# A change to a kernel

A Trainium2 kernel in Tile. Each change is traced through the code before it is run; then its result is given, and at the end why.

## The inputs

From the reference program:

~~~python
D_MODEL = 1024
BATCH = 1
SEQ = 2048
DEPTH = 1
CHUNK = 64
D_MIX = D_MODEL
D_A = D_MIX // 2
D_B = D_MIX - D_A
A_HEADS = 4
A_BLOCK = 128
A_HEAD_DIM = D_A // A_HEADS
B_HEADS = 4
B_DK = D_B // 2
B_DV = D_B
B_HEAD_K = B_DK // B_HEADS
B_HEAD_V = B_DV // B_HEADS
B_GATE_RANK = 16
B_GATE_TAU = 16.0
D_FF = 4 * D_MODEL
D_IN = 2 * D_A + 2 * B_DK + 2 * B_DV + B_GATE_RANK
EPS = 1e-6
kernel_name = "hybrid_gmlp_gla_sqrelu_sandwich"
_drawn_inputs = setup_inputs
def setup_inputs(seed: int = 0) -> dict:
    key = jax.random.key(seed)
    ks = jax.random.split(key, 20)
    n = jax.random.normal
    def gain(k, d):
        return 1.0 + 0.05 * n(k, (DEPTH, d), jnp.float32)
    return {
        "x": n(ks[0], (BATCH, SEQ, D_MODEL), jnp.float32),
        "pre_mix_g": gain(ks[1], D_MODEL),
        "w_in": n(ks[2], (DEPTH, D_MODEL, D_IN), jnp.float32) * D_MODEL ** -0.5,
        "gmlp_ln_g": gain(ks[3], D_A),
        "gmlp_ln_b": 0.02 * n(ks[4], (DEPTH, D_A), jnp.float32),
        "gmlp_ws": n(ks[5], (DEPTH, A_HEADS, A_BLOCK, A_BLOCK), jnp.float32) * A_BLOCK ** -0.5,
        "gmlp_bs": 1.0 + 0.1 * n(ks[6], (DEPTH, A_HEADS, A_BLOCK), jnp.float32),
        "gmlp_out_g": gain(ks[7], D_A),
        "gla_gate_w": n(ks[8], (DEPTH, B_GATE_RANK, B_DK), jnp.float32) * B_GATE_RANK ** -0.5,
        "gla_gate_b": 0.5 * n(ks[9], (DEPTH, B_DK), jnp.float32),
        "gla_out_g": gain(ks[10], B_DV),
        "w_out": n(ks[11], (DEPTH, D_MIX, D_MODEL), jnp.float32) * D_MIX ** -0.5,
        "post_mix_g": gain(ks[12], D_MODEL),
        "pre_ff_g": gain(ks[13], D_MODEL),
        "w_ff1": n(ks[14], (DEPTH, D_MODEL, D_FF), jnp.float32) * D_MODEL ** -0.5,
        "w_ff2": n(ks[15], (DEPTH, D_FF, D_MODEL), jnp.float32) * D_FF ** -0.5,
        "post_ff_g": gain(ks[16], D_MODEL),
    }
def setup_inputs(seed=0):
    import zlib
    import numpy as np
    out = dict(_drawn_inputs(seed))
    spreads = {}
    factors = {'gmlp_ln_g': 10.357,
     'gmlp_ln_b': 25.083,
     'gla_out_g': 2.869,
     'gmlp_bs': 3.854,
     'gmlp_out_g': 2.971}
    for name, (base, spread) in spreads.items():
        noise = np.random.default_rng([zlib.crc32(name.encode()), seed]).standard_normal(out[name].shape)
        drawn = base * np.exp(spread * noise) if base else spread * noise
        out[name] = __import__('jax').numpy.asarray(drawn.astype(out[name].dtype))
    for name, factor in factors.items():
        out[name] = (out[name] * factor).astype(out[name].dtype)
    return out
~~~

## The kernel

This version passes the check below. Parts that the changes do not touch are left out, as marked.

~~~python
from contextlib import ExitStack
import numpy as np
import concourse.bass as bass
import concourse.tile as tile
from concourse import mybir
from concourse._compat import with_exitstack
F32 = mybir.dt.float32
F32R = mybir.dt.float32r
U32 = mybir.dt.uint32
AF = mybir.ActivationFunctionType
ALU = mybir.AluOpType
PSUM = bass.MemoryType.PSUM
DRAM = bass.MemoryType.DRAM
P = 128
D = 1024
S = 2048
KT = D // P
DFF = 4 * D
EPS = 1e-6
TB = 512
NB = S // TB
TPB = TB // P
NT = S // P
NBIG = 36
# ... lines 25 to 36 stand in the diff
    "k": [(1280, 256)],
    "g": [(2048, 512)],
    "v": [(512, 512)],
    "u": [(0, 512)],
}
class Jobs:
    def __init__(self):
        self.queue = []
        self.active = []
        self.now = 0
    def add(self, *jobs):
        self.queue.extend(jobs)
    def step(self):
        for j, (fn, most) in enumerate(self.queue):
            if len(self.active) >= 4:
                break
            if sum(x[0] == most for x in self.active) < most:
                self.active.append([most, fn(), 0])
                self.queue.pop(j)
                break
        for x in self.active:
            if x[2] <= self.now:
                wait = next(x[1], None)
                if wait is None:
                    self.active.remove(x)
                else:
                    x[2] = self.now + wait
                return True
        return False
    def tick(self, steps=1):
        self.now += 1
        for _ in range(steps):
            self.step()
    def drain(self):
        while self.queue or self.active:
            if not self.step():
                self.now += 1
@with_exitstack
def trunk(
    ctx: ExitStack, tc, x, xt, pre_mix_g, w_in, ln_g, ln_b, wst, bst, out_g, gate_w, gate_b,
    w_out, post_mix_g, pre_ff_g, w1, w2, post_ff_g, tri, sel, mask, ident_in, out,
):
    nc = tc.nc
    v, a, pe, pool, dma = nc.vector, nc.scalar, nc.tensor, nc.gpsimd, nc.sync
    ctx.enter_context(tc.manual_schedule(engines={mybir.EngineType.PE}))
    cst = ctx.enter_context(tc.tile_pool(name="cst", bufs=1))
# ... lines 83 to 94 stand in the diff
    dma.dma_start(gpre, pre_mix_g)
    ident = cst.tile([P, P], F32, name="ident")
    outg = cst.tile([P, KT], F32, name="outg")
    fgt = cst.tile([P, KT], F32, name="fgt")
    def slot(name, dt=F32, tag="big"):
        return big.tile([P, 512], dt, name=name, tag=tag, bufs=4 if tag == "four" else NBIG)
    def split_lo(out_lo, src, hi):
        v.tensor_tensor(out_lo, src, hi.bitcast(F32), ALU.subtract)
    def mm3(ps, ahi, alo, bhi, blo, start, stop):
        pe.matmul(ps, ahi, blo, start=start, stop=False)
        pe.matmul(ps, ahi, bhi, start=False, stop=False)
        pe.matmul(ps, alo, bhi, start=False, stop=stop)
    def bank(name, tag="mx"):
        return ps.tile([P, 512], F32, name=name, tag=tag)
    def rsqrt(small, ss, n, scale, name):
        r = small.tile([P, n], F32, name=f"rs_{name}", tag="rs", bufs=6)
        v.tensor_scalar(r, ss, scale, EPS, ALU.mult, ALU.add)
        pool.tensor_tensor(r, r, mhalf[:, :n], ALU.pow)
        return r
    lng = mix.tile([P, 512], F32, name="lng")
    lnb = mix.tile([P, 512], F32, name="lnb")
    gw = mix.tile([16, 256], F32, name="gw")
    gb = mix.tile([P, 256], F32, name="gb")
    wt = mix.tile([P, 512], F32, name="wt")
    bs = mix.tile([P, 4], F32, name="bs")
    msk = mix.tile([P, P], U32, name="msk")
    trif = mix.tile([P, 260], F32, name="trif")
    trir = mix.tile([P, 260], F32R, name="trir")
    stm = [mix.tile([P, 512], F32, name=f"stm{i}") for i in range(2)]
    qtm = [mix.tile([P, 512], F32, name=f"qtm{i}") for i in range(2)]
    pg = wp.tile([P, D], F32, name="pg", tag="pg")
    def consts():
        dma.dma_start(ident, ident_in)
        dma.dma_start(gw, gate_w)
        dma.dma_start(gb, gate_b.partition_broadcast(P))
        dma.dma_start(msk, mask)
        dma.dma_start(trif[:, 0:256], tri)
        dma.dma_start(trif[:, 256:258], sel)
        dma.dma_start(lng, ln_g.partition_broadcast(P))
        dma.dma_start(lnb, ln_b.partition_broadcast(P))
        dma.dma_start(wt, wst)
        dma.dma_start(bs, bst)
        dma.dma_start(outg, out_g)
        dma.dma_start(fgt, pre_ff_g)
        dma.dma_start(pg, post_mix_g.partition_broadcast(P))
        v.tensor_copy(trir[:, 0:258], trif[:, 0:258])
        v.memset(wt.rearrange("p (h i) -> p h i", h=4)[64:P, :, 0:64], 0.0)
        for s in stm + qtm:
            v.memset(s, 0.0)
    def stage(name):
        return wp.tile([P, 512], F32, name=name, tag="ws", bufs=NS)
    loads = {}
    def load_y(b, k):
        xs = stage(f"xt_{b}_{k}")
        dma.dma_start(xs, xt[k * P:(k + 1) * P, b * TB:(b + 1) * TB])
        hi, lo = slot(f"yh_{b}_{k}", F32R), slot(f"yl_{b}_{k}", F32R)
        a.activation(hi, xs, AF.Copy, scale=gpre[:, k:k + 1])
        v.scalar_tensor_tensor(lo, xs, gpre[:, k:k + 1], hi.bitcast(F32), ALU.mult, ALU.subtract)
        return hi, lo
    def load_w(name, src, cols, k, gain=None):
        st = stage(f"ws_{name}_{k}")
        at = 0
        for c0, c in cols:
# ... lines 158 to 165 stand in the diff
            split_lo(lo, st, hi)
        else:
            a.activation(hi, st, AF.Copy, scale=gain)
            v.scalar_tensor_tensor(lo, st, gain, hi.bitcast(F32), ALU.mult, ALU.subtract)
        return hi, lo
    def product(name, ks, lhs, rhs, evac, steps=1, before=None):
        pss = None
        for k in ks:
            if before:
                before(k)
            wh, wl = rhs(k)
            lh = [lhs(k, t) for t in range(TPB)]
            if pss is None:
                pss = [bank(f"pp_{name}_{t}", "mm") for t in range(TPB)]
            for t in range(TPB):
                mm3(pss[t][:, :wh.shape[-1]], *lh[t], wh, wl, k == ks[0], k == ks[-1])
            if k == ks[-1]:
                for t in range(TPB):
                    evac(t, pss[t][:, :wh.shape[-1]])
            jobs.tick(steps)
    def stats_x(b):
        ss = mix.tile([P, 2, TPB], F32, name=f"ssx{b}", tag="ssx", bufs=2)
        for t in range(TPB):
            for hf in range(2):
                xr = stage(f"xr_{b}_{t}_{hf}")
                i = b * TPB + t
                dma.dma_start(xr, x[i * P:(i + 1) * P, hf * 512:(hf + 1) * 512])
                a.activation(xr, xr, AF.Square, accum_out=ss[:, hf, t:t + 1])
                if (t, hf) != (TPB - 1, 1):
                    yield
        s1, s2 = ss[:, 0, :], ss[:, 1, :]
        v.tensor_tensor(s1, s1, s2, ALU.add)
        r = mix.tile([P, TPB], F32, name=f"rx{b}", tag="rx", bufs=2)
        v.tensor_scalar(r, s1, 1.0 / D, EPS, ALU.mult, ALU.add)
        pool.tensor_tensor(r, r, mhalf[:, :TPB], ALU.pow)
        rx[b] = r
    jobs = Jobs()
    rx = {}
    ys = {}
    z = {}
    ab = {}
    state = None
    def put(i, src, part):
        pt = bank(f"pt{i}_{part}")
        for k in range(4):
            pe.transpose(pt[:, k * P:(k + 1) * P], src[:, k * P:(k + 1) * P], ident)
        hi, lo = slot(f"abh{i}_{part}", F32R), slot(f"abl{i}_{part}", F32R)
        a.copy(hi, pt)
        split_lo(lo, pt, hi)
        ab[i, part] = (hi, lo)
    table = None
    def lookup(out_, in_, func, **kw):
        nonlocal table
        both = func in (AF.Exp, AF.Ln)
        pre = None
        if both and table != "ln":
            pre = tc.keep_in_program_order(a.preload_act_table_set("natural_log_exp_and_others"))
        r = a.activation(out_, in_, func, **kw)
        if pre is not None:
            tc.keep_in_program_order(r)
        if func != AF.Copy:
            table = "ln" if both else func
    def gla(i):
        nonlocal state
        qlr, kk, vb, sg = z.pop(("q", i)), z.pop(("k", i)), z.pop(("vb", i)), z.pop(("g", i))
        p0 = bank(f"lt{i}")
        pe.transpose(p0[0:16, 0:P], qlr[:, 256:272], ident)
        lrt = mix.tile([16, P], F32, name=f"lrt{i}", tag="lrt", bufs=2)
        v.tensor_copy(lrt, p0[0:16, 0:P])
        yield 1
        p1 = bank(f"gt{i}")
        pe.matmul(p1[:, 0:256], lrt, gw, start=True, stop=True)
        xs = mix.tile([P, 256], F32, name=f"xs{i}", tag="xs", bufs=2)
        v.tensor_tensor(xs, p1[:, 0:256], gb, ALU.add)
        e = mix.tile([P, 256], F32, name=f"e{i}", tag="e", bufs=2)
        a.activation(e, xs, AF.Abs)
        lookup(e, e, AF.Exp, scale=-1.0)
        lookup(e, e, AF.Ln, bias=1.0)
        v.scalar_tensor_tensor(xs, xs, 0.0, e, ALU.min, ALU.subtract)
        lah = mix.tile([P, 256], F32R, name=f"lah{i}", tag="lah", bufs=2)
        lal = mix.tile([P, 256], F32R, name=f"lal{i}", tag="lal", bufs=2)
        v.tensor_copy(lah, xs)
        split_lo(lal, xs, lah)
        yield 3
        p2 = bank(f"cm{i}")
        for n, m in ((0, 0), (256, P)):
            pe.matmul(p2[:, n:n + 256], trir[:, m:m + P], lal, start=True, stop=False)
            pe.matmul(p2[:, n:n + 256], trir[:, m:m + P], lah, start=False, stop=True)
        p3 = bank(f"dc{i}")
        for hf in range(2):
            sl = slice(hf * P, (hf + 1) * P)
            pe.matmul(p3[:, 2 * hf:2 * hf + 2], lal[:, sl], trir[:, 256:258], start=True, stop=False)
            pe.matmul(p3[:, 2 * hf:2 * hf + 2], lah[:, sl], trir[:, 256:258], start=False, stop=True)
# ... lines 259 to 262 left out
        lookup(e1, p2[:, 0:256], AF.Exp)
        lookup(e2, p2[:, 0:256], AF.Exp, scale=-1.0)
        lookup(e3, p2[:, 256:512], AF.Exp)
# ... lines 266 to 269 left out
        v.scalar_tensor_tensor(qe, qlr[:, 0:256], 0.125, e1, ALU.mult, ALU.mult)
        v.tensor_tensor(ke, kk, e2, ALU.mult)
        pool.tensor_tensor(kd, kk, e3, ALU.mult)
        yield 2
        p4 = bank(f"qk{i}")
# ... lines 275 to 278 left out
        a.copy(kt, p4[:, 256:512])
# ... lines 280 to 282 left out
        a.copy(qv[0:64, :, 0, :], pv[0:64])
        v.tensor_copy(qv[64:P, :, 1, :], pv[64:P])
        yield 1
        p5 = bank(f"sc{i}")
        for hf in range(2):
            sl = slice(hf * 256, (hf + 1) * 256)
            pe.matmul(p5[:, sl], kt[:, hf * P:(hf + 1) * P], qt[:, sl], start=True, stop=True)
        sm = stm[i % 2]
        v.copy_predicated(
            sm.rearrange("p (h i) -> p h i", h=4), msk.unsqueeze(1).broadcast_to([P, 4, P]),
            p5.rearrange("p (h i) -> p h i", h=4),
        )
        before = state
        if before is not None:
            sp = mix.tile([P, 256], F32, name=f"sp{i}", tag="sp", bufs=2)
            for hf in range(2):
                v.tensor_scalar(sp[:, hf * P:(hf + 1) * P], before[:, hf * P:(hf + 1) * P],
                                dec[:, 2 * hf:2 * hf + 1], None, ALU.mult)
        if i < NT - 1:
            p7 = bank(f"up{i}")
# ... lines 303 to 306 left out
            state = mix.tile([P, 256], F32, name=f"st{i}", tag="st", bufs=2)
            for hf in range(2):
                sl = slice(hf * P, (hf + 1) * P)
                if before is None:
                    v.tensor_copy(state[:, sl], p7[:, sl])
                else:
                    v.scalar_tensor_tensor(state[:, sl], before[:, sl], dec[:, 2 * hf + 1:2 * hf + 2],
                                           p7[:, sl], ALU.mult, ALU.add)
        yield 2
        p6 = bank(f"o{i}")
        for h in range(4):
            hs, hf = slice(h * P, (h + 1) * P), h // 2
            pe.matmul(p6[:, hs], sm[:, hs], vb[:, hs], start=True, stop=before is None)
            if before is not None:
                pe.matmul(p6[:, hs], qt[:, hs], sp[:, hf * P:(hf + 1) * P], start=False, stop=True)
        ss = mix.tile([P, 4], F32, name=f"sso{i}", tag="sso", bufs=2)
        for h in range(4):
            a.activation(jk(i, h), p6[:, h * P:(h + 1) * P], AF.Square,
                         accum_out=ss[:, h:h + 1])
        r = rsqrt(mix, ss, 4, 1.0 / P, f"o{i}")
        for h in range(4):
            hs = slice(h * P, (h + 1) * P)
            v.scalar_tensor_tensor(sg[:, hs], p6[:, hs], r[:, h:h + 1], sg[:, hs], ALU.mult, ALU.mult)
        yield 2
        put(i, sg, 1)
    def jk(i, h):
        return mix.tile([P, P], F32, name=f"jo{i}_{h}", tag="jo", bufs=1)
    def spatial(i):
        vv = z["v", i]
        st = mix.tile([P, 6], F32, name=f"bn{i}", tag="bn", bufs=2)
        v.bn_stats(st, vv)
        mv = mix.tile([P, 2], F32, name=f"mv{i}", tag="mv", bufs=2)
        v.bn_aggr(mv, st)
        r = rsqrt(mix, mv[:, 1:2], 1, 1.0, f"v{i}")
        v.scalar_tensor_tensor(vv, vv, mv[:, 0:1], lng, ALU.subtract, ALU.mult)
        v.scalar_tensor_tensor(vv, vv, r, lnb, ALU.mult, ALU.add)
        yield 2
        p0 = bank(f"mixd{i}")
        for h in range(4):
            hs = slice(h * P, (h + 1) * P)
            pe.matmul(p0[:, hs], wt[:, hs], vv[:, hs], start=True, stop=True)
        v.tensor_tensor(
            vv.rearrange("p (h c) -> p h c", h=4), p0.rearrange("p (h c) -> p h c", h=4),
            bs.unsqueeze(2).broadcast_to([P, 4, P]), ALU.add,
        )
        ab[i, 3] = True
    def gate(i):
        u, vv = z.pop(("u", i)), z.pop(("v", i))
        v.tensor_tensor(u, u, vv, ALU.mult)
        ss = mix.tile([P, 1], F32, name=f"ssa{i}", tag="ssa", bufs=2)
        a.activation(vv, u, AF.Square, accum_out=ss)
        r = rsqrt(mix, ss, 1, 1.0 / 512, f"a{i}")
        v.tensor_scalar(u, u, r, None, ALU.mult)
        yield 2
        put(i, u, 0)
    def finish(b, part):
        while b >= 0 and any((i, part) not in ab for i in range(b * TPB, (b + 1) * TPB)):
            if not jobs.step():
                jobs.now += 1
    mm_out = {}
    def out_evac(b, hf):
        def go(t, pst):
            i = b * TPB + t
            if hf == 0:
                h = wp.tile([P, D], F32, name=f"h{i}", tag="h", bufs=4)
                ss = wp.tile([P, 2], F32, name=f"ssm{i}", tag="ssm", bufs=5)
                mm_out[i] = (h, ss)
            h, ss = mm_out[i]
            cs = slice(hf * 512, (hf + 1) * 512)
            a.activation(h[:, cs], pst, AF.Square, accum_out=ss[:, hf:hf + 1])
            v.tensor_tensor(h[:, cs], pst, pg[:, cs], ALU.mult)
        return go
    def hpost(i):
        b, t = i // TPB, i % TPB
        h, ss = mm_out.pop(i)
        po_, tag, n = (f, "acc", 2) if i in (NT - 4, NT - 3) else (wp, "xr", 4)
        xr = po_.tile([P, D], F32, name=f"xq{i}", tag=tag, bufs=n)
        with tc.issue_after(loads[f"{min(b + 1, NB - 1)}_k"]):
            dma.dma_start(xr, x[i * P:(i + 1) * P, :])
        v.tensor_tensor(ss[:, 0:1], ss[:, 0:1], ss[:, 1:2], ALU.add)
        r = rsqrt(wp, ss[:, 0:1], 1, 1.0 / D, f"m{i}")
        v.scalar_tensor_tensor(h, h, r, xr, ALU.mult, ALU.add)
        dma.dma_start(h_d[i], h)
        a.activation(xr, h, AF.Square, accum_out=ss[:, 1:2])
        r = rsqrt(wp, ss[:, 1:2], 1, 1.0 / D, f"h{i}")
        a.activation(xr, h, AF.Copy, scale=r)
        yield LATER if i >= NT - 2 else 3
        for hf in range(2):
            pt = bank(f"ht{i}_{hf}")
            for k in range(4):
                c = hf * 512 + k * P
                pe.transpose(pt[:, k * P:(k + 1) * P], xr[:, c:c + P], ident)
            hs = wp.tile([P, 512], F32, name=f"hts{i}_{hf}", tag="hts", bufs=2)
            v.tensor_tensor(
                hs.rearrange("p (k t) -> p k t", k=4), pt.rearrange("p (k t) -> p k t", k=4),
                fgt[:, hf * 4:hf * 4 + 4].unsqueeze(2).broadcast_to([P, 4, P]), ALU.mult,
            )
            dma.dma_start(ht_d[b][:, hf * 4:hf * 4 + 4, t * P:(t + 1) * P],
                          hs.rearrange("p (k t) -> p k t", k=4))
            if hf == 0:
                yield 1
        ab[i, 2] = True
    def row(t):
        return slice(t * P, (t + 1) * P)
    def out_proj(b, steps=2):
        def before(hf, k):
            if k == 0:
                finish(b, 0)
            if k == 3:
                finish(b - 1, 2)
        for hf in range(2):
            product(
                f"o{b}_{hf}", [4, 5, 6, 7, 0, 1, 2, 3],
                lambda k, t: tuple(z_[:, row(k % 4)] for z_ in ab[b * TPB + t, k // 4]),
                lambda k: load_w(f"o{b}_{hf}", w_out, [(hf * 512, 512)], k, outg[:, k:k + 1]),
                out_evac(b, hf), steps, lambda k: before(hf, k),
            )
    def y(b):
        def part(k, t):
            if (b, k) not in ys:
                ys[b, k] = load_y(b, k)
            return tuple(z_[:, row(t)] for z_ in ys[b, k])
        return part
    def keep(b, key, func):
        def go(t, pst):
            i = b * TPB + t
            if key in "qk":
                zt = mix.tile([P, pst.shape[-1]], F32, name=f"z{key}_{i}", tag=f"z{key}", bufs=4)
            else:
                zt = slot(f"z{key}_{i}", tag="four" if key == "g" else "big")
            if func is None:
                v.tensor_scalar(zt, pst, rx[b][:, t:t + 1], None, ALU.mult)
            else:
                lookup(zt, pst, func, scale=rx[b][:, t:t + 1])
            z[key, i] = zt
        return go
    def group(b, g, func, before=None):
        product(f"{b}_{g}", range(KT), y(b), lambda k: load_w(f"{b}_{g}", w_in, GROUPS[g], k),
                keep(b, g, func), 2, before)
    for b in range(NB):
        tiles = range(b * TPB, (b + 1) * TPB)
        if b == 0:
            stats = stats_x(0)
            def before_g(k):
                if k >= 4:
                    next(stats, None)
                    next(stats, None)
            group(b, "g", AF.Silu, before_g)
        group(b, "vb", AF.Copy)
        if b == 0:
            with tc.issue_after(loads["0_vb"]):
                consts()
        group(b, "q", None)
        group(b, "k", None)
        if b > 0:
            group(b, "g", AF.Silu, lambda k: finish(b - 1, 1) if k == KT - 1 else None)
        jobs.add(*((lambda i=i: gla(i), 2) for i in tiles))
        if b > 0:
            out_proj(b - 1)
            jobs.add(*((lambda i=i - TPB: hpost(i), 3) for i in tiles))
        group(b, "v", AF.Gelu_apprx_tanh)
        jobs.add(*((lambda i=i: spatial(i), 4) for i in tiles))
        if b < NB - 1:
            stats = stats_x(b + 1)
            def before_u(k):
                next(stats, None)
                if k > 0:
                    ys[b + 1, k - 1] = load_y(b + 1, k - 1)
            group(b, "u", AF.Gelu_apprx_tanh, before_u)
            ys[b + 1, KT - 1] = load_y(b + 1, KT - 1)
        else:
            group(b, "u", AF.Gelu_apprx_tanh)
        finish(b, 3)
        jobs.add(*((lambda i=i: gate(i), 4) for i in tiles))
# ... lines 481 to 678 stand in the diff
    mid = 64
    tri = np.zeros((P, 256), np.float32)
    tri[:, :P] = np.where((i >= mid) & (j >= mid) & (j <= i), 1 / tau, 0) - np.where(
        (i < mid) & (j > i) & (j < mid), 1 / tau, 0
    )
    tri[:, P:] = np.where(j > i, 1 / tau, 0)
    sel = np.zeros((P, 2), np.float32)
    sel[:mid, 0] = 1 / tau
    sel[:, 1] = 1 / tau
    mask = (j <= i).astype(np.uint32)
    return tri, sel, mask, np.eye(P, dtype=np.float32)
def kernel(x, pre_mix_g, w_in, gmlp_ln_g, gmlp_ln_b, gmlp_ws, gmlp_bs, gmlp_out_g, gla_gate_w, gla_gate_b,
           gla_out_g, w_out, post_mix_g, pre_ff_g, w_ff1, w_ff2, post_ff_g):
    import concourse.bacc as bacc
    from concourse.bass_utils import run_bass_kernel_spmd
    def c(z):
        return np.ascontiguousarray(z)
    x2 = c(np.asarray(x)[0])
    tri, sel, mask, ident = _constants()
    ins = {
        "x": x2,
        "xt": c(x2.T),
        "pre_mix_g": c(np.asarray(pre_mix_g)[0].reshape(KT, P).T),
        "w_in": c(np.asarray(w_in)[0]),
        "ln_g": c(np.asarray(gmlp_ln_g)[0]),
        "ln_b": c(np.asarray(gmlp_ln_b)[0]),
        "wst": c(np.asarray(gmlp_ws)[0].transpose(2, 0, 1).reshape(P, 512)),
        "bst": c(np.asarray(gmlp_bs)[0].T),
        "out_g": c(np.concatenate([np.asarray(gmlp_out_g)[0], np.asarray(gla_out_g)[0]]).reshape(KT, P).T),
        "gate_w": c(np.asarray(gla_gate_w)[0]),
        "gate_b": c(np.asarray(gla_gate_b)[0]),
        "w_out": c(np.asarray(w_out)[0]),
        "post_mix_g": c(np.asarray(post_mix_g)[0]),
        "pre_ff_g": c(np.asarray(pre_ff_g)[0].reshape(KT, P).T),
        "w1": c(np.asarray(w_ff1)[0].reshape(KT, P, DFF // P, P).transpose(2, 1, 0, 3).reshape(DFF // P, P, D)),
        "w2": c(np.asarray(w_ff2)[0]),
        "post_ff_g": c(np.asarray(post_ff_g)[0]),
        "tri": tri,
        "sel": sel,
        "mask": mask,
        "ident": ident,
    }
    nc = bacc.Bacc("TRN2", target_bir_lowering=False, num_devices=1)
    aps = [nc.dram_tensor(f"in_{n}", z.shape, mybir.dt.from_np(z.dtype), kind="ExternalInput").ap()
           for n, z in ins.items()]
    out = nc.dram_tensor("out_0", (S, D), F32, kind="ExternalOutput").ap()
    with tile.TileContext(nc) as tc:
        trunk(tc, *aps, out)
    r = run_bass_kernel_spmd(nc, [{f"in_{n}": z for n, z in ins.items()}], core_ids=[0])
    return r.results[0]["out_0"].reshape(1, S, D)
~~~

## The check

Each version is built for the chip and then run in the instruction-level simulator with its race detector on. The run must end, and the outputs must be finite and agree with the reference within bounds. A version can fail by a data race, a semaphore race, a deadlock, NaN or inf, wrong values, a read of memory that it has not written, or a refusal by the build. The simulator fills memory that was never written with NaN and refuses most reads of bytes that still belong to an earlier tile. Tile gives a tile its slot at its first write; tiles of one tag take their slots in the order in which the code first writes them, while other ready work may be reordered; a deadlock over slots is found when the kernel is built.

## Change 1, to the kernel above

~~~diff
--- before.py
+++ after.py
@@ -25,12 +25,14 @@
 NW = 6
 NS = 5
 NQ = 16
-PASSES = [(0, 640), (640, 768), (1408, 640)]
-HM = 384
-DELAY = 3
-LASTV = 1
-AT = (0, 2)
+RP = 1024
+NP = S // RP
+H = RP // 2
+NPAIR = H // P
+NC = NQ // 2
+NSP = 36
 LATER = 6
+WINO = (("a11", "b11"), ("a12", "b21"), ("s2", "t2"), ("s3", "t3"), ("a22", "t4"), ("s1", "t1"), ("s4", "b22"))
 GROUPS = {
     "vb": [(1536, 512)],
     "q": [(1024, 256), (2560, 16)],
@@ -83,12 +85,16 @@
     dram = ctx.enter_context(tc.tile_pool(name="dram", bufs=1, space=DRAM))
     ps = ctx.enter_context(tc.tile_pool(name="ps", bufs=4, space=PSUM))
     wp = ctx.enter_context(tc.tile_pool(name="wp", bufs=1, reuse_waits="tile"))
+    wqp = ctx.enter_context(ExitStack())
+    wq = wqp.enter_context(tc.tile_pool(name="wq", bufs=1, side="right", reuse_waits="tile"))
     bigp = ctx.enter_context(ExitStack())
     big = bigp.enter_context(tc.tile_pool(name="big", bufs=1, reuse_waits="tile"))
     mixp = ctx.enter_context(ExitStack())
     mix = mixp.enter_context(tc.tile_pool(name="mix", bufs=1, side="right", reuse_waits="tile"))
     h_d = [dram.tile([P, D], F32, name=f"h_d{i}") for i in range(NT)]
     ht_d = [dram.tile([P, KT, TB], F32, name=f"ht_d{b}") for b in range(NB)]
+    f_d = [[dram.tile([P, 2, D], F32, name=f"f_d{p}_{q}") for q in range(NQ)] for p in range(NP)]
+    t_d = [{key: dram.tile([P, 2, 2, 512], F32, name=f"t_d{c}_{key}") for _, key in WINO} for c in range(NC)]
     mhalf = cst.tile([P, 4], F32, name="mhalf")
     v.memset(mhalf, -0.5)
     gpre = cst.tile([P, KT], F32, name="gpre")
@@ -158,8 +164,8 @@
             last = dma.dma_start(st[:, at:at + c], src[k * P:(k + 1) * P, c0:c0 + c])
             at += c
         loads[name] = last.ins
-        hi = wp.tile([P, 512], F32R, name=f"wh_{name}_{k}", tag="wh", bufs=NW)
-        lo = wp.tile([P, 512], F32R, name=f"wl_{name}_{k}", tag="wl", bufs=NW)
+        hi = wq.tile([P, 512], F32R, name=f"wh_{name}_{k}", tag="wh", bufs=NW)
+        lo = wq.tile([P, 512], F32R, name=f"wl_{name}_{k}", tag="wl", bufs=NW)
         hi, lo, st = hi[:, :at], lo[:, :at], st[:, :at]
         if gain is None:
             a.copy(hi, st)
@@ -481,198 +487,257 @@
     out_proj(NB - 1, 4)
     mixp.close()
     bigp.close()
-    f = ctx.enter_context(tc.tile_pool(name="f", bufs=1, reuse_waits="tile"))
-    fr = ctx.enter_context(tc.tile_pool(name="fr", bufs=1, side="right", reuse_waits="tile"))
-    pfg = wp.tile([P, D], F32, name="pfg", tag="pg")
-    dma.dma_start(pfg, post_ff_g.partition_broadcast(P))
+    f1p = ctx.enter_context(ExitStack())
+    f = f1p.enter_context(tc.tile_pool(name="f", bufs=1, reuse_waits="tile"))
+    fr = f1p.enter_context(tc.tile_pool(name="fr", bufs=1, side="right", reuse_waits="tile"))
     jobs.add(*((lambda i=i: hpost(i), 4) for i in tiles))
     ht = {}
+    def plus(eng, out_, x_, y_):
+        eng.tensor_tensor(out_, x_, y_, ALU.add)
     def minus(eng, out_, x_, y_):
         eng.tensor_tensor(out_, x_, y_, ALU.subtract)
+    def right_sums(part, t1, t2):
+        def one():
+            minus(pool, t1, part["b12"], part["b11"])
+            minus(v, t2, part["b22"], t1)
+            part["t1"], part["t2"] = t1, t2
+        def three():
+            part["t3"] = part["b12"]
+            minus(pool, part["t3"], part["b22"], part["b12"])
+        def four():
+            part["t4"] = part["b21"]
+            minus(v, part["t4"], part["b21"], part["t2"])
+        return {"t2": one, "t3": three, "t4": four}
+    RIGHT = [key for _, key in WINO]
     def load_ht(p, ks):
-        t0, n = PASSES[p]
-        h = n // 2
-        part = {}
+        parts, steps = {}, {}
         for k in ks:
+            part = parts[k] = {}
             for c in range(2):
                 st = wp.tile([P, D], F32, name=f"hs{p}_{k}_{c}", tag="xr", bufs=4)
-                at = t0
-                while at < t0 + n:
-                    b, o = at // TB, at % TB
-                    m = min(TB - o, t0 + n - at)
-                    dma.dma_start(st[:, at - t0:at - t0 + m], ht_d[b][:, k + 4 * c, o:o + m])
-                    at += m
-                part[f"b{c + 1}1", k], part[f"b{c + 1}2", k] = st[:, 0:h], st[:, h:n]
-            for key in ("t1", "t2"):
-                part[key, k] = fr.tile([P, HM], F32, name=f"{key}_{p}_{k}", tag="c", bufs=5)[:, :h]
-        for key in ("b11", "t2", "b21", "t3", "t4", "t1", "b22"):
+                for n in range(2):
+                    dma.dma_start(st[:, n * H:(n + 1) * H], ht_d[2 * p + n][:, k + 4 * c, :])
+                part[f"b{c + 1}1"], part[f"b{c + 1}2"] = st[:, 0:H], st[:, H:RP]
+            steps[k] = right_sums(part, stage(f"t1_{p}_{k}"), stage(f"t2_{p}_{k}"))
+        for key in RIGHT:
             for k in ks:
-                if key == "t2":
-                    minus(pool, part["t1", k], part["b12", k], part["b11", k])
-                    minus(v, part["t2", k], part["b22", k], part["t1", k])
-                if key == "t3":
-                    part["t3", k] = part["b12", k]
-                    minus(pool, part["t3", k], part["b22", k], part["b12", k])
-                if key == "t4":
-                    part["t4", k] = part["b21", k]
-                    minus(v, part["t4", k], part["b21", k], part["t2", k])
+                if key in steps[k]:
+                    steps[k][key]()
             for k in ks:
                 po_, tag = (fr, "hta") if k < 2 else (f, "htb")
-                hi = po_.tile([P, HM], F32R, name=f"hh{p}_{k}_{key}", tag=tag, bufs=28)[:, :h]
-                lo = po_.tile([P, HM], F32R, name=f"hl{p}_{k}_{key}", tag=tag, bufs=28)[:, :h]
-                a.copy(hi, part[key, k])
-                split_lo(lo, part[key, k], hi)
+                hi = po_.tile([P, H], F32R, name=f"hh{p}_{k}_{key}", tag=tag, bufs=28)
+                lo = po_.tile([P, H], F32R, name=f"hl{p}_{k}_{key}", tag=tag, bufs=28)
+                a.copy(hi, parts[k][key])
+                split_lo(lo, parts[k][key], hi)
                 ht[p, key, k] = (hi, lo)
     lhs = {}
-    def left(name, x_, eng):
-        hi = wp.tile([P, 512], F32R, name=f"wh_{name}", tag="wh", bufs=NW)
-        lo = wp.tile([P, 512], F32R, name=f"wl_{name}", tag="wl", bufs=NW)
-        a.copy(hi, x_)
-        minus(eng, lo, x_, hi.bitcast(F32))
-        return hi, lo
     def prep(p, q):
         w = []
         for n in range(2):
             st = wp.tile([P, D], F32, name=f"w1s{p}_{q}_{n}", tag="xr", bufs=4)
             dma.dma_start(st, w1[2 * q + n])
             w += [st[:, 0:512], st[:, 512:D]]
-        a11, a12, a21, a22 = w
-        s1, s2, s3, s4 = (stage(f"s{p}_{q}_{j}") for j in range(4))
-        pool.tensor_tensor(s1, a21, a22, ALU.add)
-        minus(pool, s2, s1, a11)
-        minus(pool, s3, a11, a21)
-        minus(pool, s4, a12, s2)
-        parts = zip(("a11", "s2", "a12", "s3", "a22", "s1", "s4"), (a11, s2, a12, s3, a22, s1, s4))
-        for name, x_ in parts:
-            lhs[p, q, name] = left(f"{p}_{q}_{name}", x_, pool if p and q == 0 else v)
+        part = dict(zip(("a11", "a12", "a21", "a22"), w))
+        s1, s2 = (stage(f"s{p}_{q}_{j}") for j in range(2))
+        plus(pool, s1, part["a21"], part["a22"])
+        minus(pool, s2, s1, part["a11"])
+        part["s1"], part["s2"] = s1, s2
+        for name, _ in WINO:
+            if name == "s3":
+                part["s3"] = part["a21"]
+                minus(pool, part["s3"], part["a11"], part["a21"])
+            if name == "s4":
+                part["s4"] = part["a12"]
+                minus(pool, part["s4"], part["a12"], s2)
+            hi = wq.tile([P, 512], F32R, name=f"wh_{p}_{q}_{name}", tag="wh", bufs=NW)
+            lo = wq.tile([P, 512], F32R, name=f"wl_{p}_{q}_{name}", tag="wl", bufs=NW)
+            a.copy(hi, part[name])
+            split_lo(lo, part[name], hi)
+            lhs[p, q, name] = hi, lo
     def ff1(p, q):
-        h = PASSES[p][1] // 2
         if (p, q, "a11") not in lhs:
             prep(p, q)
         banks = {}
-        def prod(name, key):
+        def part(name, key, ks):
+            hi, lo = lhs[p, q, name]
+            if name not in banks:
+                banks[name] = bank(f"pf{p}_{q}_{name}", "mm")
+            for k in ks:
+                sl = slice(k * P, (k + 1) * P)
+                mm3(banks[name], hi[:, sl], lo[:, sl], *ht[p, key, k], k == 0, k == 3)
+        def prod(n):
+            name, key = WINO[n]
             if name not in banks:
                 part(name, key, range(4))
             jobs.tick(2)
             return banks[name]
-        def part(name, key, ks):
-            hi, lo = lhs[p, q, name]
-            ps_ = banks.setdefault(name, None)
-            if ps_ is None:
-                ps_ = banks[name] = bank(f"pf{p}_{q}_{name}", "mm")[:, :h]
-            for k in ks:
-                sl = slice(k * P, (k + 1) * P)
-                mm3(ps_, hi[:, sl], lo[:, sl], *ht[p, key, k], k == 0, k == 3)
-        def plus(out_, x_, y_):
-            v.tensor_tensor(out_, x_, y_, ALU.add)
-        def temp(name):
-            return fr.tile([P, HM], F32, name=f"c{p}_{q}_{name}", tag="c", bufs=5)[:, :h]
-        fh = [f.tile([P, 2 * HM], F32R, name=f"fh{p}_{q}_{n}", tag="fh", bufs=2) for n in range(2)]
-        fl = [f.tile([P, 2 * HM], F32R, name=f"fl{p}_{q}_{n}", tag="fl", bufs=2) for n in range(2)]
-        def finish_f(x_, n, j):
-            js = slice(j * h, (j + 1) * h)
+        po_, tag, n = (f, "tst", 2) if (p, q) == (0, 0) else (wp, "h", 4)
+        ux = po_.tile([P, D], F32, name=f"ux{p}_{q}", tag=tag, bufs=n)
+        uy = po_.tile([P, D], F32, name=f"uy{p}_{q}", tag=tag, bufs=n)
+        u1, u4, u2, u3 = ux[:, 0:H], ux[:, H:RP], uy[:, 0:H], uy[:, H:RP]
+        def square(x_):
             a.activation(x_, x_, AF.Relu)
             a.activation(x_, x_, AF.Square)
-            a.copy(fh[n][:, js], x_)
-            split_lo(fl[n][:, js], x_, fh[n][:, js])
         if q == 0:
-            first = (("a11", "b11"), ("s2", "t2"), ("a12", "b21"), ("s3", "t3"))
             for ks in ((0, 1), (2, 3)):
-                for name, key in first:
+                for name, key in WINO[:4]:
                     part(name, key, ks)
-        u1, u2, u3, u4 = temp("u1"), temp("u2"), temp("u3"), temp("u4")
-        a.copy(u1, prod("a11", "b11"))
-        plus(u2, u1, prod("s2", "t2"))
-        plus(u1, u1, prod("a12", "b21"))
-        finish_f(u1, 0, 0)
-        plus(u3, u2, prod("s3", "t3"))
-        plus(u4, u3, prod("a22", "t4"))
-        finish_f(u4, 1, 0)
-        p5 = prod("s1", "t1")
-        plus(u2, u2, p5)
-        plus(u3, u3, p5)
-        finish_f(u3, 1, 1)
-        plus(u2, u2, prod("s4", "b22"))
-        finish_f(u2, 0, 1)
-        return list(zip(fh, fl))
-    def tail(i, x_, r, p):
-        if p + 1 < len(PASSES):
-            hr = [stage(f"hr{i}_{hf}") for hf in range(2)]
-        else:
-            hrow = wp.tile([P, D], F32, name=f"hr{i}", tag="xr", bufs=4)
-            hr = [hrow[:, 0:512], hrow[:, 512:D]]
-        for hf in range(2):
-            dma.dma_start(hr[hf], h_d[i][:, hf * 512:(hf + 1) * 512])
-        eng = v if i >= NT - LASTV else pool
-        for hf in range(2):
-            cs = slice(hf * 512, (hf + 1) * 512)
-            eng.tensor_tensor(x_[:, cs], x_[:, cs], pfg[:, cs], ALU.mult)
-        for hf in range(2):
-            cs = slice(hf * 512, (hf + 1) * 512)
-            v.scalar_tensor_tensor(hr[hf], x_[:, cs], r, hr[hf], ALU.mult, ALU.add)
-            dma.dma_start(out[i * P:(i + 1) * P, cs], hr[hf])
-        yield 0
-    tails = []
+        p1 = prod(0)
+        a.copy(u2, p1)
+        p2 = prod(1)
+        plus(v, u1, u2, p2)
+        square(u1)
+        plus(v, u2, u2, prod(2))
+        plus(v, u3, u2, prod(3))
+        plus(v, u4, u3, prod(4))
+        square(u4)
+        dma.dma_start(f_d[p][q][:, 0, :], ux)
+        p5 = prod(5)
+        plus(v, u3, u3, p5)
+        square(u3)
+        plus(v, u2, u2, p5)
+        plus(v, u2, u2, prod(6))
+        square(u2)
+        dma.dma_start(f_d[p][q][:, 1, :], uy)
+    def prep_right(q):
+        c, kk = q // 2, q % 2
+        w = []
+        for n in range(2):
+            st = wp.tile([P, D], F32, name=f"w2s{q}_{n}", tag="xr", bufs=4)
+            i = 2 * q + n
+            dma.dma_start(st, w2[i * P:(i + 1) * P, :])
+            w += [st[:, 0:512], st[:, 512:D]]
+        part = dict(zip(("b11", "b12", "b21", "b22"), w))
+        steps = right_sums(part, stage(f"v1_{q}"), stage(f"v2_{q}"))
+        for key in RIGHT:
+            if key in steps:
+                steps[key]()
+            ts = f.tile([P, 2, 512], F32R, name=f"ts{q}_{key}", tag="tst", bufs=2)
+            a.copy(ts[:, 0, :], part[key])
+            split_lo(ts[:, 1, :], part[key], ts[:, 0, :])
+            dma.dma_start(t_d[c][key][:, kk, :, :], ts.bitcast(F32))
     load_ht(0, (0, 1))
     prep(0, 0)
     load_ht(0, (2, 3))
-    for p in range(len(PASSES)):
-        t0, nt = PASSES[p][0] // P, PASSES[p][1] // P
-        acc = [None] * nt
+    for p in range(NP):
         for q in range(NQ):
-            fs = ff1(p, q)
-            w2s = []
-            for n in range(2):
-                c = 2 * q + n
-                w2h = f.tile([P, D], F32R, name=f"w2h{p}_{c}", tag="w2h", bufs=2)
-                w2l = f.tile([P, D], F32R, name=f"w2l{p}_{c}", tag="w2l", bufs=2)
-                if (p, q) == (0, 0):
-                    cuts = [(slice(at, at + 512), stage(f"w2s{p}_{c}_{at}")) for at in (0, 512)]
+            ff1(p, q)
+            if q == 0:
+                jobs.drain()
+            if q % 2:
+                prep_right((p * NQ + q) // 2)
+            if q == NQ - 1 and p + 1 < NP:
+                jobs.drain()
+                prep(p + 1, 0)
+                load_ht(p + 1, (0, 1))
+                load_ht(p + 1, (2, 3))
+    f1p.close()
+    wqp.close()
+    g = ctx.enter_context(tc.tile_pool(name="g", bufs=1, reuse_waits="tile"))
+    ga = ctx.enter_context(tc.tile_pool(name="ga", bufs=1, side="right", reuse_waits="tile"))
+    gt = ctx.enter_context(tc.tile_pool(name="gt", bufs=1, side="right", reuse_waits="tile"))
+    gb_ = ctx.enter_context(tc.tile_pool(name="gb", bufs=1, side="right", reuse_waits="tile"))
+    pfg = wp.tile([P, D], F32, name="pfg", tag="pg")
+    dma.dma_start(pfg, post_ff_g.partition_broadcast(P))
+    left, acc = {}, {}
+    def load_f(p, c):
+        parts = []
+        for kk in range(2):
+            fx = wp.tile([P, D], F32, name=f"fx{p}_{c}_{kk}", tag="xr", bufs=4)
+            fy = wp.tile([P, D], F32, name=f"fy{p}_{c}_{kk}", tag="xr", bufs=4)
+            q = 2 * c + kk
+            dma.dma_start(fx, f_d[p][q][:, 0, :])
+            dma.dma_start(fy, f_d[p][q][:, 1, :])
+            parts.append({"a11": fx[:, 0:H], "a12": fx[:, H:RP], "a21": fy[:, 0:H], "a22": fy[:, H:RP]})
+        for kk, part in enumerate(parts):
+            s1, s2 = (stage(f"r{p}_{c}_{kk}_{j}") for j in range(2))
+            plus(pool, s1, part["a21"], part["a22"])
+            minus(pool, s2, s1, part["a11"])
+            part["s1"], part["s2"] = s1, s2
+        for name, _ in WINO:
+            for kk, part in enumerate(parts):
+                if name == "s3":
+                    part["s3"] = part["a21"]
+                    minus(pool, part["s3"], part["a11"], part["a21"])
+                if name == "s4":
+                    part["s4"] = part["a12"]
+                    minus(pool, part["s4"], part["a12"], part["s2"])
+            for kk, part in enumerate(parts):
+                hi = g.tile([P, H], F32R, name=f"sh{p}_{c}_{kk}_{name}", tag="s", bufs=NSP)
+                lo = g.tile([P, H], F32R, name=f"sl{p}_{c}_{kk}_{name}", tag="s", bufs=NSP)
+                a.copy(hi, part[name])
+                split_lo(lo, part[name], hi)
+                left[p, c, name, kk] = hi, lo
+            yield
+    def new_acc(p, n, r):
+        po_, bufs = (ga, 12) if n < 3 else (gb_, 16)
+        acc[p, n, r] = po_.tile([P, 512], F32, name=f"acc{p}_{n}_{r}", tag="acc", bufs=bufs)
+        return acc[p, n, r]
+    def norm(p, i, x_, ss, late):
+        hr = wp.tile([P, D], F32, name=f"hr{i}", tag="h", bufs=4)
+        dma.dma_start(hr, h_d[i])
+        v.tensor_tensor(ss[:, 0:1], ss[:, 0:1], ss[:, 1:2], ALU.add)
+        r = rsqrt(g, ss[:, 0:1], 1, 1.0 / D, f"f{i}")
+        for hf in range(2):
+            cs = slice(hf * 512, (hf + 1) * 512)
+            v.scalar_tensor_tensor(x_[hf], x_[hf], r, pfg[:, cs], ALU.mult, ALU.mult)
+            plus(v if late else pool, hr[:, cs], hr[:, cs], x_[hf])
+            dma.dma_start(out[i * P:(i + 1) * P, cs], hr[:, cs])
+    def square_sum(x_, ss):
+        jq = g.tile([P, 512], F32, name=f"jq{bank_no[0]}", tag="jq", bufs=1)
+        bank_no[0] += 1
+        a.activation(jq, x_, AF.Square, accum_out=ss)
+    bank_no = [0]
+    def ff2(p, c, ahead):
+        last = c == NC - 1
+        sums = {}
+        for n, (name, key) in enumerate(WINO):
+            tt = gt.tile([P, 2, 2, 512], F32R, name=f"tt{p}_{c}_{key}", tag="tt", bufs=3)
+            dma.dma_start(tt.bitcast(F32), t_d[c][key])
+            for r in range(NPAIR):
+                if last and n == 0:
+                    for m in range(2):
+                        sums[r, m] = g.tile([P, 2], F32, name=f"ssf{p}_{r}_{m}", tag="ssf", bufs=8)
+                if last and n in (1, 2):
+                    plus(pool, acc[p, n, r], acc[p, n, r], acc[p, 0, r])
+                if last and n in (3, 4):
+                    plus(pool, acc[p, n, r], acc[p, n, r], acc[p, n - 1, r])
+                ps_ = bank(f"po{p}_{c}_{n}_{r}", "mm" if bank_no[0] % 2 else "mx")
+                bank_no[0] += 1
+                rs = slice(r * P, (r + 1) * P)
+                for kk in range(2):
+                    hi, lo = left[p, c, name, kk]
+                    mm3(ps_, hi[:, rs], lo[:, rs], tt[:, kk, 0, :], tt[:, kk, 1, :], kk == 0, kk == 1)
+                if c == 0:
+                    a.copy(new_acc(p, n, r), ps_)
                 else:
-                    cuts = [(slice(0, D), wp.tile([P, D], F32, name=f"w2s{p}_{c}", tag="xr", bufs=4))]
-                for cs, st in cuts:
-                    dma.dma_start(st, w2[c * P:(c + 1) * P, cs])
-                    a.copy(w2h[:, cs], st)
-                    minus(pool if p and q == 0 and n == 1 else v, w2l[:, cs], st, w2h[:, cs].bitcast(F32))
-                w2s.append((w2h, w2l))
-            if q == NQ - 1 and p + 1 < len(PASSES):
-                prep(p + 1, 0)
-            if q == NQ - 1 and p + 1 < len(PASSES) and AT[0] < 0:
-                load_ht(p + 1, (0, 1))
-            for t in range(nt):
-                i = t0 + t
-                last = q == NQ - 1
-                if q == 0:
-                    if t < 4:
-                        acc[t] = wp.tile([P, D], F32, name=f"acc{i}", tag="h", bufs=4)
-                    else:
-                        acc[t] = f.tile([P, D], F32, name=f"acc{i}", tag="acc", bufs=2)
-                if last:
-                    ss = f.tile([P, 2], F32, name=f"ssf{i}", tag="ssf", bufs=6)
-                for hf in range(2):
-                    cs = slice(hf * 512, (hf + 1) * 512)
-                    po = bank(f"po{q}_{i}_{hf}")
-                    for n in range(2):
-                        mm3(po, fs[n][0][:, row(t)], fs[n][1][:, row(t)], w2s[n][0][:, cs], w2s[n][1][:, cs],
-                            n == 0, n == 1)
-                    jobs.tick(1)
-                    if q == 0:
-                        a.copy(acc[t][:, cs], po)
-                    else:
-                        v.tensor_tensor(acc[t][:, cs], acc[t][:, cs], po, ALU.add)
-                    if last:
-                        a.activation(po, acc[t][:, cs], AF.Square, accum_out=ss[:, hf:hf + 1])
-                if last:
-                    v.tensor_tensor(ss[:, 0:1], ss[:, 0:1], ss[:, 1:2], ALU.add)
-                    r = rsqrt(f, ss[:, 0:1], 1, 1.0 / D, f"f{i}")
-                    tails.append(lambda i=i, x_=acc[t], r=r, p=p: tail(i, x_, r, p))
-                    if t >= DELAY or p + 1 == len(PASSES):
-                        next(tails.pop(0)(), None)
-                    if p + 1 < len(PASSES) and t in AT:
-                        k = 2 * AT.index(t)
-                        load_ht(p + 1, (k, k + 1))
-        jobs.add(*((x_, 1) for x_ in tails))
-        tails = []
+                    plus(v, acc[p, n, r], acc[p, n, r], ps_)
+                if not last:
+                    continue
+                x_ = acc[p, n, r]
+                i, j = p * 2 * NPAIR + r, p * 2 * NPAIR + NPAIR + r
+                late = p == NP - 1 and r >= NPAIR - 2
+                if n == 1:
+                    square_sum(x_, sums[r, 0][:, 0:1])
+                elif n == 4:
+                    square_sum(x_, sums[r, 1][:, 0:1])
+                elif n == 5:
+                    plus(pool, acc[p, 3, r], acc[p, 3, r], x_)
+                    plus(pool, acc[p, 2, r], acc[p, 2, r], x_)
+                    plus(pool, acc[p, 6, r], acc[p, 6, r], acc[p, 2, r])
+                    square_sum(acc[p, 3, r], sums[r, 1][:, 1:2])
+                    norm(p, j, (acc[p, 4, r], acc[p, 3, r]), sums[r, 1], late)
+                elif n == 6:
+                    square_sum(x_, sums[r, 0][:, 1:2])
+                    norm(p, i, (acc[p, 1, r], x_), sums[r, 0], late)
+            next(ahead, None)
+    steps = [(p, c) for p in range(NP) for c in range(NC)]
+    for _ in load_f(*steps[0]):
+        pass
+    for n, pc in enumerate(steps):
+        ahead = load_f(*steps[n + 1]) if n + 1 < len(steps) else iter(())
+        next(ahead, None)
+        ff2(*pc, ahead)
 def _constants():
     tau = 16.0
     j, i = np.arange(P)[:, None], np.arange(P)[None, :]
~~~

### Trace

1. The hunks, in order.
- Constants: PASSES, HM, DELAY, LASTV and AT go. RP=1024, NP=2, H=512, NPAIR=4, NC=8, NSP=36 and WINO come. NW=6, NS=5, NQ=16 stay.
- Pools: a right-side pool `wq` and DRAM tiles `f_d`, `t_d`.
- `load_w`: tags `wh`, `wl` move from `wp` to `wq`.
- Second half: ff1 now covers 1024 tokens per pass and stores squares to `f_d`. `right_sums` is added, and `load_ht` and `prep` are rewritten (tags `xr`, `ws`, `wh`, `wl`, `hta`, `htb`). `prep_right` fills `t_d` through `tst`. `load_f` and `ff2` do a Winograd product over `s`, `tt`, `acc`, with `norm` at the end.

2. Is the ff1 algebra right? `a.copy(u2, p1)` is a11·b11. u1 = u2 + a12·b21 = C11. u2 += s2·t2, u3 = u2 + s3·t3, u4 = u3 + a22·t4 with t4 = b21−t2, so u4 = C21. u3 + s1·t1 = C22, and u2 + s1·t1 + s4·b22 = C12. `ux` holds [C11|C21] and `uy` holds [C12|C22]. `load_f` reads fx as a11, a12 and fy as a21, a22, which is the transposed left operand with tokens as rows. This closes.

3. Are the in-place sums safe? `part["t3"] = part["b12"]` overwrites b12 after t1 used it. t4 overwrites b21, the second key, after its split. s3 overwrites a21 after s1. s4 overwrites a12 after a12's split. Values hold. One lifetime changes, though: s4 was a `stage` tile and now lives in `w[1]`, that is, in columns 512:D of the `xr` tile `w1s{p}_{q}_0`.

4. Space during ff1, in bytes per partition: `hta` 28·2048 = 57344, `htb` the same, `tst` 8192, `acc` 8192, `wh`+`wl` 24576, `xr` 16384, `h` 16384, `ws` 10240, `hts` 4096, `pg` 4096. The sum is 206848, plus under 2 KiB of constants and small tiles. The Trainium skill gives about 208 KiB usable (the SBUF page), 212992 bytes. It fits. In ff2: `s` 73728, `jq` 2048, `ga` 24576, `gb` 32768, `tt` 24576, `wp` 51200, sum 208896 plus small tiles. It fits too.

5. Slots for `prep(0, 0)`. `wh` has 6 slots and WINO gives 7 left parts, s4 the seventh. `wh_0_0_s4` waits until a11's matmuls are finished, and `w1s0_0_0` stays held until s4 is split. Can pass 0 still run?
- `load_ht(0, (0, 1))` is written before prep, so its four `xr` tiles finish and free.
- prep takes two. `w1s0_0_1` (a21/s3, a22) frees after the fifth part.
- `hs0_2_0`, `hs0_2_1` and then `hs0_3_0` take the rest. `hs0_3_1` waits.
- PE order is manual: a11, a12, s2, s3 with k = 0, 1, all present, then a11 with k = 2, 3. That last needs only b11, from `hs0_2_0` and `hs0_3_0`, both loaded. a11 frees, s4 is split, `w1s0_0_0` frees and `hs0_3_1` loads.
Pass 0 gets through, narrowly.

6. Slots at the boundary. At p=0, q=15 the order is `jobs.drain()`, `prep(p + 1, 0)`, `load_ht(p + 1, (0, 1))`, `load_ht(p + 1, (2, 3))`. Here prep comes before the k = 0, 1 loads. Earlier `xr` users (hpost, `prep_right(7)`) finish by themselves.
- `xr` first writes in order: `w1s1_0_0`, `w1s1_0_1`, `hs1_0_0`, `hs1_0_1`, `hs1_1_0`, `hs1_1_1`.
- `wh` in order: a11, a12, s2, s3, a22, s1 fill six slots once ff1(0,15) is done. s4 needs a seventh.
- `w1s1_0_1` frees after a22 is split. `w1s1_0_0` is held for s4.
- The four slots then hold `w1s1_0_0`, `hs1_0_0`, `hs1_0_1`, `hs1_1_0`. `hs1_1_1` waits.

7. Can one of the four free without `hs1_1_1`?
- `hs1_0_0` holds b11 and b12, the latter becoming t3 at the fourth key. The `hta` first writes run by key, then k: (b11,0), (b11,1), (b21,0), (b21,1), then t2 and t3. `hh1_1_b21` reads `hs1_1_1`, so the later `hta` writes stop behind it, the k=0 ones for t3 included. `hs1_0_0` stays held.
- `hs1_0_1` holds b21/t4 and b22, later keys still. Held.
- `hs1_1_0` holds b12/t3 of k=1. Held.
- `w1s1_0_0` needs a slot for `wh_1_0_s4`.

8. Can a `wh` slot free? In ff1(1,0), q == 0, so the PE order is `for ks in ((0, 1), (2, 3)): for name, key in WINO[:4]`. The first part, a11 with b11 for k = 0, 1, can run. The second is a12 with b21 for k = 0, 1 and reads `ht[1, "b21", 1]`, which comes from `hs1_1_1`. It waits. a11's last matmuls (k = 2, 3) come after it in PE order, so a11 is not released. a12, s2 and s3 finish later still, and a22 and s1 are used only by `prod(4)` and `prod(5)`. No `wh` slot frees.

9. The cycle: `hs1_1_1` waits for an `xr` slot; `w1s1_0_0` waits for s4's split; s4 waits for a `wh` slot; a11 waits for its k = 2, 3 matmuls; those stand behind the a12·b21 matmul for k=1, which waits for `hs1_1_1`. Might reordering break it? PE is under `tc.manual_schedule`, and the first writes of `hta`, `xr` and `wh` keep code order within each tag. Other engines running ready work change none of these five edges. The four PSUM banks `mm` are enough for the first four products and play no part.

10. Are the stage tiles an escape or a further block? s1 and s2 take two `ws` slots and free after the s1 split and the s4 subtraction, which needs only a12's split. No effect on the cycle.

11. Remaining places, briefly. In ff2, `acc` has 12 slots for n<3 and 16 for n≥3, matching 3·4 and 4·4 tiles. `prep_right` covers q = 0..15 through (p·16+q)//2. At c=7, acc1 += acc0 gives C11 and acc2 += acc0 gives U2. acc3 += acc2 and acc4 += acc3 give U3 and C21. n=5 adds s1·t1 to acc3 and acc2, and acc6 += acc2 gives C12. These are right. Pool operands there are all SBUF, as the PSUM page requires.

12. Weighing. The algebra, space and ff2 sums hold. The cycle at the start of pass 1 is certain on every schedule that keeps tag order and PE order, and it is met when slots are assigned at build. The forecast is a deadlock over slots.

Verdict before the run: it deadlocks (chance of passing: 7 in 100).

### Result

The version deadlocked.

~~~text
DeadlockException: Deadlock detected!
Tile wh_1_0_s4_11013 (needed by I-11015, InstTensorCopy from kernel.py::554) is waiting for a slot of tag 'wh' of pool 'wq' (bufs=6); all of that tag's slots are held by wh_1_0_a11_10987, wh_1_0_a12_10991, wh_1_0_a22_11004, wh_1_0_s1_11008, wh_1_0_s2_10995, wh_1_0_s3_11000.
Tile hs1_1_1_11028 (needed by I-11029, InstDMACopy from kernel.py::519) is waiting for a slot of tag 'xr' of pool 'wp' (bufs=4); all of that tag's slots are held by hs1_0_0_11017, hs1_0_1_11020, hs1_1_0_11025, w1s1_0_0_10979.
If the tiles on a line above must be live at the same time, raise bufs= for their tag or give some of them another tag.
  line 790, in kernel: with tile.TileContext(nc) as tc:
~~~

## Trying a fix

Steps 6 to 9 found this fault. The `wh` line shows `wh_1_0_s4` behind six slots with `wh_1_0_a11` among them; the `xr` line shows `hs1_1_1` behind four, with `w1s1_0_0` one of them. The repair must load k = 0, 1 before `prep(p + 1, 0)`.

~~~diff
--- before.py
+++ after.py
@@ -629,6 +629,6 @@
             if q == NQ - 1 and p + 1 < NP:
                 jobs.drain()
+                load_ht(p + 1, (0, 1))
                 prep(p + 1, 0)
-                load_ht(p + 1, (0, 1))
                 load_ht(p + 1, (2, 3))
     f1p.close()
~~~

The boundary now has the order of pass 0. The four `xr` tiles for k = 0, 1 free without `prep`, so all four first products can start; a11's k = 2, 3 matmuls then need only `hs1_2_0` and `hs1_3_0`, which fit beside `w1s1_0_0` and `hs1_2_1`. That frees a `wh` slot for s4 and then an `xr` slot for `hs1_3_1`. No bytes are added. The remaining risk is ff2, whose 36 `s` slots, 28 accumulators and space recount correctly but which this build may not have reached. Chance of passing: 84 in 100.

The patched version passed the check.

The run confirms that the reordered boundary builds without a slot deadlock and that ff2, its space and its values pass; the patched version was not run on a chip. The patch cures the fault. It gives up queueing pass 1's w1 loads ahead of the k = 0, 1 loads. The first try's "must load" is too strong: giving s4 a `stage` tile again, as before change 1, would also break the cycle, because `w1s1_0_0` would then be freed without waiting for a `wh` slot.

## Why change 1 failed

The rule that decides the case comes from the message and the slot rule under "The check": a tile waits while every slot of its tag is held, and tiles of one tag are first written in code order. The kernel before change 1 also had six `wh` slots, but there s4 was a `stage` tile, so an s4 that waited for its split held no `xr` slot.

On a chip. The build stops while the instructions are being ordered, so no program exists and nothing reaches a chip.

The trace in hindsight. No error showed in the deciding steps 6 to 9, and the message bears out their slot counts. Its two waits do not name the PE link, which comes from the code. Step 5's reading that pass 0 gets through fits the message, which names only pass-1 tiles, and the patched version, which uses that call order at both places. The patched version passes with the algebra, ff2 and space of steps 2, 4 and 11 unchanged. No deciding step rested on a left-out line.

To carry over. When a change makes an operand of a prefetch live inside its staging tile, count the parts against the slots of their tag. Then follow whether the first release needs a load that comes later in the staging tag, at the first pass and at each pass boundary, where the call order may differ.
